# A change to a kernel

A Trainium2 kernel in raw Bass. Each change is traced through the code before it is run; then its result is given, and at the end why.

## The inputs

From the reference program:

~~~python
D_MODEL = 2048
BATCH = 1
SEQ = 256
DEPTH = 2
CHUNK = 64
N_A = DEPTH // 2
N_B = DEPTH - N_A
CONV_WIDTH = 31
SB_HEADS = 16
SB_HEAD_DIM = D_MODEL // SB_HEADS
Q_BLOCK = 128
PEER_HEADS = 8
N_KEYS = 128
N_EXPERTS = N_KEYS * N_KEYS
PEER_TOPK = 16
D_QUERY = 256
D_QHALF = D_QUERY // 2
TOKEN_BLOCK = 128
ALPHA = (2.0 * DEPTH) ** 0.25
DEEPNORM_BETA = (8.0 * DEPTH) ** -0.25
LN_EPS = 1e-5
kernel_name = "yoco_conformer_stickbreaking_peer"
_drawn_inputs = setup_inputs
def setup_inputs(seed: int = 0) -> dict:
    key = jax.random.key(seed)
    ks = jax.random.split(key, 20)
    D = D_MODEL
    f32 = jnp.float32
    nrm = lambda k, shape, scale: jax.random.normal(k, shape, f32) * scale
    return {
        "x": jax.random.normal(ks[0], (BATCH, SEQ, D), f32),
        "conv_w_in": nrm(ks[1], (N_A, D, 2 * D), D ** -0.5),
        "conv_b_in": nrm(ks[2], (N_A, 2 * D), 0.02),
        "conv_w_dw": nrm(ks[3], (N_A, CONV_WIDTH, 1, D), CONV_WIDTH ** -0.5),
        "conv_b_dw": nrm(ks[4], (N_A, D), 0.02),
        "conv_ln_g": 1.0 + nrm(ks[5], (N_A, D), 0.02),
        "conv_ln_b": nrm(ks[6], (N_A, D), 0.02),
        "conv_w_out": nrm(ks[7], (N_A, D, D), D ** -0.5 * DEEPNORM_BETA),
        "conv_b_out": nrm(ks[8], (N_A, D), 0.02),
        "attn_w_kv": jnp.concatenate([
            nrm(ks[9], (D, D), D ** -0.5),
            nrm(ks[10], (D, D), D ** -0.5 * DEEPNORM_BETA)], axis=1),
        "attn_w_q": nrm(ks[11], (N_B, D, D), D ** -0.5),
        "attn_w_o": nrm(ks[12], (N_B, D, D), D ** -0.5 * DEEPNORM_BETA),
        "peer_w_q": nrm(ks[13], (DEPTH, D, PEER_HEADS * D_QUERY), D ** -0.5),
        "peer_sub_keys": nrm(ks[14], (DEPTH, PEER_HEADS, 2, N_KEYS, D_QHALF), D_QHALF ** -0.5),
        "peer_u": nrm(ks[15], (DEPTH, N_EXPERTS, D), D ** -0.5),
        "peer_v": nrm(ks[16], (DEPTH, N_EXPERTS, D), DEEPNORM_BETA),
        "ln_g": 1.0 + nrm(ks[17], (DEPTH, 2, D), 0.02),
        "ln_b": nrm(ks[18], (DEPTH, 2, D), 0.02),
    }
def setup_inputs(seed=0):
    import zlib
    import numpy as np
    out = dict(_drawn_inputs(seed))
    spreads = {}
    factors = {}
    for name, (base, spread) in spreads.items():
        noise = np.random.default_rng([zlib.crc32(name.encode()), seed]).standard_normal(out[name].shape)
        drawn = base * np.exp(spread * noise) if base else spread * noise
        out[name] = __import__('jax').numpy.asarray(drawn.astype(out[name].dtype))
    for name, factor in factors.items():
        out[name] = (out[name] * factor).astype(out[name].dtype)
    return out
~~~

## The kernel

This version passes the check below. Parts that the changes do not touch are left out, as marked.

~~~python
from contextlib import ExitStack
import concourse.bass as bass
from concourse import mybir
F32 = mybir.dt.float32
F32R = mybir.dt.float32r
U32 = mybir.dt.uint32
F8 = mybir.dt.float8e4
ALU = mybir.AluOpType
ACT = mybir.ActivationFunctionType
AX_X = mybir.AxisListType.X
P = 128
LN_EPS = 1e-5
TOPK = 16
RING = 4
U_RING = 8
TURNED = (0, 4)
G_RING = 6
# ... lines 18 to 21 left out
FIRST_ADDS = 32
OPEN_GATHERS = 48
LAST = 6
DOUBLE = 2
# ... lines 26 to 35 left out
def build(nc, x, conv_w_in, conv_b_in, conv_w_dw, conv_b_dw, conv_ln_g, conv_ln_b, conv_w_out, conv_b_out,
          attn_w_kv, attn_w_q, attn_w_o, peer_w_q, peer_sub_keys, peer_u, peer_v, ln_g, ln_b, out):
    _, S, D = x.shape
    KC = D // P
    TB = S // P
    W = conv_w_dw.shape[1]
    PAD = W - 1
    HEADS = D // P
    LAYERS, PH, _, NKEY, DQ = peer_sub_keys.shape
    HC = PH * 2
    NEXP = peer_u.shape[1]
    SLOTS = PH * TOPK
    GROUPS = SLOTS // U_RING
    DOTTED = [s for s in range(U_RING) if s not in TURNED]
# ... lines 50 to 55 stand in the diff
    LOOP_ADDS = TILES // G_RING // 2 * 2 * G_RING
    V_COPIES = (LOOP_ADDS - OPEN_GATHERS) // G_RING
    ALPHA = (2.0 * LAYERS) ** 0.25
    SCALE = float(P) ** -0.5
    def head_at(h):
        return HEAD_STEPS * h + (PART_STEPS if h >= EARLY_HEADS else 0)
    def part_at(tb, half):
        n = 2 * tb + half
        return HEAD_STEPS * (PH if n else EARLY_HEADS) + PART_STEPS * n
    Q = D // 512
# ... lines 66 to 77 left out
    with ExitStack() as ctx:
# ... lines 79 to 82 left out
        ps = ctx.enter_context(nc.psum_tensor("ps", [P, 8, 512], F32))
# ... lines 84 to 106 left out
        index = sb("index", [P, TB, SLOTS], U32)
        index_v = sb("index_v", [P, TB, SLOTS], U32)
        gate = sb("gate", [P, TB, SLOTS])
        index_now = sb("index_now", [P, 2, U_RING], U32)
        index_add = sb("index_add", [P, 2, TB, G_RING // TB], U32)
        coef = sb("coef", [P, TB, SLOTS])
        logits = sb("logits", [P, PH, TOPK])
        row_j = sb("row_j", [P, 2, SLOTS], U32)
        row_f = sb("row_f", [P, 2, SLOTS])
        gsum = sb("gsum", [P, 2, PH])
        by_slot = sb("by_slot", [P, TB, 3, P])
        row_e = nc.alloc_sbuf_tensor_at("row_e", [P, TB, 2, SLOTS], F32, offset=vec_at)
# ... lines 119 to 130 left out
        open_weight = nc.alloc_sbuf_tensor_at("open_weight", [P, 2, P], F32, offset=taps_at)
# ... lines 132 to 171 left out
        hot = view(16384, SLOTS, TOPK)
# ... lines 173 to 184 left out
        u_row = [sem(f"u_row{i}") for i in range(U_RING)]
        open_row = [sem(f"open_row{i}") for i in range(OPEN_TILES)]
        g_row = [sem(f"g_row{i}") for i in range(G_RING)]
# ... lines 188 to 214 left out
        u_used = sem("u_used")
        dot_x_turned, dot_x_taken = sem("dot_x_turned"), sem("dot_x_taken")
        u_turned, u_taken = sem("u_turned"), sem("u_taken")
        h_steps, h_taken = sem("h_steps"), sem("h_taken")
        g_used, d_used = sem("g_used"), sem("d_used")
        dense_stats = sem("dense_stats")
        last_diag, last_sum = sem("last_diag"), sem("last_sum")
        gelu_done, coef_done = sem("gelu_done"), sem("coef_done")
# ... lines 223 to 226 left out
        open_diag = sem("open_diag")
# ... lines 228 to 257 left out
        def u_tile(s):
            m = (s + U_RING - OPEN_TILES) % U_RING
            return ring[:, m // 2, (m % 2) * D:(m % 2 + 1) * D]
        def first_tile(s):
            return ln_rows[:, s, :] if s < OPEN_TILES else u_tile(s)
        def first_row(s):
            return open_row[s] if s < OPEN_TILES else u_row[s]
        def row_at(layer, tb, s):
            return ((layer * TB + tb) * GROUPS + 1 - (layer + 1 if s < OPEN_TILES else 0)) * 16
        def first_at(layer, s):
            return (layer + 1) * 16 if s < OPEN_TILES else row_at(layer, 0, s)
        def turned_banks(h):
            return ps[:, Q + 2 * h:Q + 2 * h + 2, :].rearrange("p a (b c) -> p (a b) c", c=P)
        def add_tile(k):
            if k < 4:
                return work[:, 16384 + k * HALF:16384 + (k + 1) * HALF]
            return more_add[:, k - 4, :]
# ... lines 275 to 284 left out
        def last_weight(j):
            return work[:, 2 * HALF + j * P:2 * HALF + (j + 1) * P]
        def dense_bank(tb, q):
            return Q * tb + q
        def coef_bank(tb):
            return (Q + 2) * tb
        def mix_bank(tb, b):
# ... lines 292 to 297 stand in the diff
            return (c + 2) * CHUNK_STEPS if c < KC // 2 else (KC // 2 + 2) * CHUNK_STEPS + (c - KC // 2) * (CHUNK_STEPS - 1)
        block = ctx.enter_context(nc.Block())
        @block.sync
        def _(sp):
            for tb in range(TB):
                sp.dma_start(x_tok[:, tb, :], x[0, tb * P:(tb + 1) * P, :]).then_inc(x_loaded, 16)
            def by_columns(w):
                return w.rearrange("(c p) n -> p c n", p=P)
            def load_chan(w, n, col):
                sp.dma_start(panel_chan(n % RING), by_columns(w)[:, :, col:col + 256]).then_inc(panel[n % RING], 16)
            def load_rows(n):
                if n and n % 2 == 0:
                    sp.wait_ge(ln_steps[n - 1], norm_at(n - 1, TB))
                for i, w in enumerate((ln_g, ln_b)):
                    sp.dma_start(ln_rows[:, i, :], w[n // 2, n % 2:n % 2 + 1, :].partition_broadcast(P)) \
                      .then_inc(rows_loaded, 16)
            def load_keys(layer):
                sp.dma_start(sk_raw, peer_sub_keys[layer].rearrange("h c k d -> k (h c) d")).then_inc(sk_loaded, 16)
# ... lines 316 to 318 left out
            sp.dma_start(vec_raw[0:NB_IN, :], conv_b_in.rearrange("l (r p) -> (l r) p", p=P)).then_inc(vec_loaded, 16)
            for i, w in enumerate((conv_b_dw, conv_ln_g, conv_ln_b)):
                at = NB_IN + i * KC
                sp.dma_start(vec_raw[at:at + KC, :], w.rearrange("l (r p) -> (l r) p", p=P)).then_inc(vec_loaded, 16)
            taps_by_row = conv_w_dw.rearrange("l w o (c p) -> (l w o c) p", p=P)
            RT = W * KC // 4
            sp.dma_start(taps_raw[0:RT, :, :], taps_by_row.rearrange("(r q) p -> q r p", q=RT)).then_inc(vec_loaded, 16)
            sp.dma_start(bias_row, conv_b_out[0:1, :].partition_broadcast(P)).then_inc(bias_loaded, 16)
# ... lines 327 to 329 left out
            with sp.Fori(1, 2 * PANELS // RING) as i:
                for s in range(RING):
                    sp.wait_ge(proj, 2 * RING * i + (2 * s - 2 * RING + (2 if s % 2 else 3)))
                    sp.dma_start(panel_chan(s), by_columns(w_in)[:, :, bass.ds(i * 512 + ((s % 2) * D + (s // 2) * 256), 256)]) \
                      .then_inc(panel[s], 16)
            def load_split(w, n, p, token_major=False, col=0):
                local = n - P_OUT
                if local < 2:
                    sp.wait_ge(proj, IN_HALVES - 5 + local)
                elif n >= P_K + 2 or n < P_K:
                    sp.wait_ge(w_split, 2 * (local - 1))
# ... lines 341 to 344 left out
                sp.dma_start(to, src).then_inc(panel[local % 2], 16)
            for p in range(PANELS):
                load_split(conv_w_out[0], P_OUT + p, p, True)
                if p == 1:
                    load_rows(0)
            for p in range(PANELS):
                load_split(peer_w_q[0], P_WQ[0] + p, p)
# ... lines 352 to 359 stand in the diff
                    sp.wait_ge(set_weighed_pool, weighed)
                    sp.wait_ge(d_used, layer * NKEY + k + 1)
                    sp.dma_start(all_v[:, k, :], rows[k * P:(k + 1) * P, HALF:D]).then_inc(v_all[k], 16)
                with sp.Fori(1, full) as i:
                    for k in range(D_RING):
                        sp.wait_ge(d_used, i * D_RING + (layer * NKEY + k + 1))
                        sp.dma_start(all_v[:, k, :], rows[bass.ds(i * (D_RING * P) + k * P, P), HALF:D]).then_inc(v_all[k], 16)
                sp.wait_ge(mix_taken, 2 + BATCHES * TB * (layer + 1))
                for k in range(D_RING):
                    if k == 2:
                        sp.wait_ge(d_used, D_RING + layer * NKEY + 2 * HALF // P)
                    row = full * D_RING + k
                    sp.dma_start(last_row(k), rows[row * P:(row + 1) * P, HALF:D]).then_inc(v_last[k], 16)
                sp.wait_ge(d_used, D_RING + layer * NKEY + full * D_RING)
                load_rows(2 * layer + 1)
            load_v(0)
            sp.wait_ge(g_used, G_RING + ADDS - 1)
# ... lines 377 to 383 left out
            for p in range(PANELS):
                load_split(attn_w_o[0], P_O + p, p, True)
                if p == 2:
                    sp.wait_ge(o_split, HEADS)
# ... lines 388 to 391 left out
            for tb in range(TB):
                for half in range(2):
                    sp.wait_ge(ln_steps[3], row_done(3, tb, 2 * half + 1))
                    cols = slice(half * (D // 2), (half + 1) * (D // 2))
                    sp.dma_start(out[0, tb * P:(tb + 1) * P, cols], x_tok[:, tb, cols]).then_inc(stored, 16)
            sp.wait_ge(stored, 16 * TB * 2)
        @block.gpsimd
        def _(pool):
# ... lines 400 to 402 left out
            pool.iota(iota_i, pattern=[[1, P]], base=0, channel_multiplier=0).then_inc(consts, 1)
            pool.wait_ge(consts, 4)
            pool.affine_select(ident[:, :], ones[:, :], pattern=[[-1, P]], base=0, channel_multiplier=1,
                               compare_op=ALU.is_equal, fill=0.0).then_inc(consts, 1)
            pool.affine_select(tri[:, :], ones[:, :], pattern=[[-1, P]], base=0, channel_multiplier=1,
                               compare_op=ALU.is_ge, fill=0.0).then_inc(consts, 1)
            pool.affine_select(causal[:, :], ones[:, :], pattern=[[1, P]], base=0, channel_multiplier=-1,
# ... lines 410 to 413 left out
            def split_half(u):
# ... lines 415 to 417 left out
                for q in range(Q):
                    part = slice(q * 512, (q + 1) * 512) if whole else (slice(None), slice(q * Q, (q + 1) * Q))
# ... lines 420 to 424 left out
            for layer in range(LAYERS):
                pool.wait_ge(w_split, U_WQ[layer])
                def copy_numbers(half, tb, slots, copies):
                    pool.tensor_copy(index_now[:, half, :], index[:, tb, slots]).then_inc(index_copied, 1)
# ... lines 429 to 431 left out
                    pool.indirect_dma_start(
                        tile, None, u_tab, bass.IndirectOffsetOnAxis(ap=index_now[:, half, s:s + 1], axis=0)).then_inc(landed_in, 16)
                def gather_tile(half, s, turns, uses):
                    if s in TURNED:
                        pool.wait_ge(u_turned, turns + (2 * TURNED.index(s) + 2))
                    else:
                        pool.wait_ge(u_used, uses + (DOTTED.index(s) + 1))
# ... lines 439 to 445 stand in the diff
                        copy_numbers(half, tb, slice(slot, slot + U_RING), copies)
                    else:
                        copy_numbers(half, tb, bass.ds(i * (2 * U_RING) + slot, U_RING), i * 2 + copies)
# ... lines 449 to 456 stand in the diff
                        pool.wait_ge(route[layer], part_at(0, 0) + PART_INDEX)
                        copy_numbers(0, 0, slice(0, U_RING), layer * (TB * GROUPS + V_COPIES) + 1)
                        for s in range(2):
                            issue(first_tile(s), 0, s, first_row(s))
                    if u == HALVES - 2:
                        pool.wait_ge(w_split, U_WQ[layer] + HALVES - 2)
                        for s in range(2, 4):
# ... lines 464 to 468 left out
                for s in range(6, U_RING):
                    issue(first_tile(s), 0, s, first_row(s))
                gather_group(0, 1, 1, None, OPEN_TILES)
                with pool.Fori(0, GROUPS // 4 - 1) as i:
                    for half in range(2):
                        gather_group(0, 2 + half, half, i)
                for tb, part in ((0, 1), (1, 0), (1, 1)):
                    pool.wait_ge(route[layer], part_at(tb, part) + PART_INDEX)
                    with pool.Fori(0, GROUPS // 4) as i:
                        for half in range(2):
                            gather_group(tb, part * (GROUPS // 2) + half, half, i)
                per = G_RING // TB
                opened = OPEN_GATHERS // G_RING
                copied = layer * (TB * GROUPS + V_COPIES) + TB * GROUPS - opened
                def gather_add(n):
                    pool.wait_ge(g_used, layer * ADDS + n + 1)
                    pool.indirect_dma_start(
                        add_tile(n % G_RING), None, v_tab,
# ... lines 487 to 493 stand in the diff
                for r in range(ROUNDS):
                    for m in range(SETS // 2, SETS):
                        n = r * SETS + m
                        pool.wait_ge(set_used, layer * ROUNDS * SETS + n + 1)
                        pool.tensor_tensor(out=hot_set[:, m, 0, :, :], in0=hot_8[:, n * PAIR:(n + 1) * PAIR, :],
                                           in1=by_slot[:, 1, 2, n * PAIR:(n + 1) * PAIR].unsqueeze(2).to_broadcast([P, PAIR, P]),
                                           op=ALU.mult).then_inc(set_weighed_pool, 1)
                    for n in range(adds_by(r - 1), adds_by(r)):
                        gather_add(G_RING + n)
                for n in range(G_RING + FIRST_ADDS, OPEN_GATHERS):
                    gather_add(n)
                def gather_adds(half, first_slot, count, copies, n):
# ... lines 506 to 508 left out
                    for k in range(TB * count):
                        pool.wait_ge(g_used, n + k)
                        pool.sem_inc(pool_tick, 1)
                        pool.indirect_dma_start(
                            add_tile(k), None, v_tab,
                            bass.IndirectOffsetOnAxis(ap=index_add[:, half, k % TB, k // TB:k // TB + 1], axis=0)).then_inc(g_row[k], 16)
                with pool.Fori(opened // 2, LOOP_ADDS // (2 * G_RING)) as i:
                    for half in range(2):
                        gather_adds(half, bass.ds(i * (2 * per) + half * per, per), per, i * 2 + (copied + half + 1),
                                    i * (2 * G_RING) + (layer * ADDS + half * G_RING + 1))
                for n in range(LOOP_ADDS, TILES):
# ... lines 520 to 526 left out
        def _(pe):
            pe.sem_inc(d_used, D_RING)
            pe.sem_inc(u_turned, 2 * NT)
            pe.sem_inc(h_steps, 2)
# ... lines 531 to 542 left out
            def passes(k, u, hi, lo, cols, x_cols):
                for w, xx in ((w_hi, hi), (w_hi, lo), (w_lo, hi)):
                    yield half_as(w, u)[:, k, cols] if cols is not None else half_as(w, u), xx[:, k, x_cols]
            def multiply_chan(u, j, split_from=None):
                for k in range(KC):
                    if split_from is not None and k % 4 == 0:
                        pe.wait_ge(x_split, split_from + k // 4 + 1)
                    for t, (w, xx) in enumerate(passes(k, u, x_hi, x_lo, slice(0, P), slice(0, S))):
                        mm = pe.matmul(ps[:, j, 0:S], w, xx, start=(k == 0 and t == 0), stop=(k == KC - 1 and t == 2))
                mm.then_inc(proj, 1)
            def split_chan(u0, taken0, split_from):
                with pe.Fori(0, HALVES // 8) as i:
# ... lines 555 to 558 left out
            def split_tok(u0, hi, lo, ready, add, bank_free=None, taken=()):
                def multiply(k, tb):
                    for q in range(Q):
# ... lines 562 to 565 left out
                        if k == 0 and bank_free is not None:
                            bank_free(Q * tb + q)
                        for t, (w, xx) in enumerate(passes(k, u0 + k, hi, lo, None, slice(tb * P, (tb + 1) * P))):
                            mm = pe.matmul(ps[:, Q * tb + q, :], xx, w[:, q * 512:(q + 1) * 512],
                                           start=(not add and k == 0 and t == 0), stop=(k == KC - 1 and t == 2),
                                           skip_group_check=True)
# ... lines 572 to 581 left out
            def residual(tb, q):
                return pe.matmul(ps[:, Q * tb + q, :], alpha_ident[:, :], x_tok[:, tb, q * 512:(q + 1) * 512],
                                 start=True, stop=True, skip_group_check=True)
            pe.wait_ge(consts, 9)
            turn_x(0)
            def claim(tb, q):
                ident_16 = ident[:, :].bitcast(mybir.dt.bfloat16)
                pe.matmul(ps[:, Q * tb + q, :], ident_16[:, 0:P], ident_16.unsqueeze(1).to_broadcast([P, 2, 2 * P]),
                          start=True, stop=True, skip_group_check=True).then_inc(bank_claimed, 1)
            def biased(tb, q):
                pe.matmul(ps[:, Q * tb + q, :], ident[:, :], x_tok[:, tb, q * 512:(q + 1) * 512],
                          start=True, stop=True, skip_group_check=True)
# ... lines 594 to 604 left out
            def hidden(first, last):
                with pe.Fori(first, last) as i:
# ... lines 607 to 633 left out
            for n in range(KC):
# ... lines 635 to 638 left out
                mm = pe.matmul(ps[:, 7, 0:S], mean_ones, conv[:, n, :], start=(n == 0), stop=(n == KC - 1), skip_group_check=True)
# ... lines 640 to 642 left out
                mm = pe.matmul(ps[:, 6, 0:S], mean_ones, squares[:, n, :], start=(n == 0), stop=(n == KC - 1), skip_group_check=True)
# ... lines 644 to 651 left out
            def peer(layer):
# ... lines 653 to 669 left out
                def query_product(m, k, w, xx, start=False, stop=False):
                    return pe.matmul(ps[:, m % 8, 0:S], half_as(w, U_WQ[layer] + m)[:, k, :], xx[:, k, :], start=start, stop=stop,
                                     skip_group_check=True)
# ... lines 673 to 715 left out
                def turn_coef(tb):
                    pe.wait_ge(numbers_taken, (layer + 1) * TB)
                    pe.wait_ge(coef_done, layer * TB + tb + 1)
                    pe.transpose(ps[:, coef_bank(tb), 0:P], coef[:, tb, :], ident[:, :]).then_inc(slot_ready, 1)
                def mix_pair(i, step, off):
                    for b in range(2):
                        n = 2 * off + b + 1
                        pe.wait_ge(hot_ready, i * (2 * step) + (layer * BATCHES + n))
                        pe.wait_ge(mix_taken, i * (2 * step) + (layer * TB * BATCHES + n))
                        for k in range(BATCH):
                            mm = pe.matmul(ps[:, mix_bank(0, b), k * P:(k + 1) * P], hot_2[:, b, k, :], hot_1[:, b, k, :], start=True, stop=True)
                        mm.then_inc(mix_ready, 1)
                def mix_round(i):
                    for m in range(SETS):
                        at = layer * ROUNDS * SETS // 2 + m % 2 + 1
                        pe.wait_ge(set_weighed if m < SETS // 2 else set_weighed_pool, i * (SETS // 2) + at)
                        if m % 2 == 0:
                            pe.wait_ge(mix_taken, i * 2 + ((layer * TB + 1) * BATCHES + m // 2 + 1))
                            pe.wait_ge(set_made, i * 2 + (layer * ROUNDS * 2 + m // 2 + 1))
                        for k in range(PAIR):
                            at = (m % 2 * PAIR + k) * P
                            mm = pe.matmul(ps[:, mix_bank(1, m // 2), at:at + P], hot_set[:, m, 1, k, :], hot_set[:, m, 0, k, :], start=True, stop=True)
                        mm.then_inc(set_used, 1)
                def turn_dot_x(tb):
                    for h in range(2):
                        for c in range(KC // 2):
                            k = h * (KC // 2) + c
                            mm = pe.transpose(turned_banks(h)[:, c, :], x_tok[:, tb, k * P:(k + 1) * P], ident[:, :])
# ... lines 744 to 750 stand in the diff
                            pe.wait_ge(first_row(s), first_at(layer, s))
                        else:
                            pe.wait_ge(u_row[s], i * 16 + row_at(layer, tb, s))
                        for h in range(2):
                            pe.wait_ge(u_taken, i * (2 * NT) + (2 * n + h + 1))
                            for c in range(KC // 2):
                                k = h * (KC // 2) + c
                                mm = pe.transpose(turned_banks(h)[:, c, :], (first_tile if opening else u_tile)(s)[:, k * P:(k + 1) * P], ident[:, :])
                            mm.then_inc(u_turned, 1)
                        pe.wait_ge(h_taken, i * NT + (n + 1))
                        for h in range(2):
                            pe.wait_ge(u_taken, i * (2 * NT) + (2 * n + h + 3))
                            for c in range(KC // 2):
                                mm = pe.matmul(ps[:, 2 + e, 0:P], u_chan[:, h, c, :], x_dot[:, h * (KC // 2) + c, :],
                                               start=(h == 0 and c == 0), stop=(h == 1 and c == KC // 2 - 1), skip_group_check=True)
                            mm.then_inc(h_steps, 1)
                turn_dot_x(0)
                turned_dots(0, 0, True)
                with pe.Fori(1, GROUPS) as i:
                    turned_dots(0, i)
                turn_dot_x(1)
                turned_dots(1, 0)
                turn_numbers()
                turned_dots(1, 1)
                turn_coef(0)
                with pe.Fori(0, DOUBLE) as i:
# ... lines 777 to 803 stand in the diff
                    for q in range(Q // 2, Q):
                        residual(tb, q)
                def weigh(row, tile, tb):
                    for q in range(Q // 2, Q):
                        mm = pe.matmul(ps[:, dense_bank(tb, q), :], mix[tb][:, row, :], tile[:, q * 512 - HALF:(q + 1) * 512 - HALF],
                                       start=False, stop=True, skip_group_check=True)
                    return mm
# ... lines 811 to 822 left out
                pe.wait_ge(g_used, G_RING + layer * ADDS + TILES - LAST)
                for j in range(LAST // TB):
                    n = TILES - LAST + TB * j + 1
                    pe.wait_ge(last_diag, layer * (LAST // TB) + j + 1)
                    pe.wait_ge(g_row[n % G_RING], ((layer + 1) * -(-(TILES - n % G_RING) // G_RING)) * 16)
                    for q in range(Q // 2):
                        mm = pe.matmul(ps[:, Q + q, :], last_weight(j), add_tile(n % G_RING)[:, q * 512:(q + 1) * 512],
                                       start=False, stop=True, skip_group_check=True)
# ... lines 831 to 835 left out
            def open_o(k, bank):
                pe.wait_ge(w_split, U_O + k + 1)
                tb, q = bank // Q, bank % Q
                for w, xx in passes(k, U_O + k, o_hi, o_lo, None, slice(tb * P, (tb + 1) * P)):
                    pe.matmul(ps[:, bank, :], xx, w[:, q * 512:(q + 1) * 512], start=False, stop=False, skip_group_check=True)
            for t in range(-2, HEADS + 3):
# ... lines 842 to 875 left out
                if 0 <= t - 3:
# ... lines 877 to 881 left out
                    pe.matmul(ps[:, b, 0:S], v_tok[:, 0, h * P:(h + 1) * P], att[:, h % 5, 0:S],
                              start=True, stop=False, skip_group_check=True)
                    pe.matmul(ps[:, b, P:S], v_tok[:, 1, h * P:(h + 1) * P], att[:, h % 5, S:AW],
                              start=False, stop=True, skip_group_check=True).then_inc(o_ready, 1)
                if 0 <= t - 1 < HEADS:
# ... lines 887 to 891 left out
                    pe.matmul(ps[:, b, 0:S], tri[:, :], soft[:, h % 3, 0:S], start=True, stop=False, skip_group_check=True)
                    pe.matmul(ps[:, b, P:S], ones[:, :], soft[:, h % 3, S:AW], start=False, stop=True, skip_group_check=True)
                    pe.matmul(ps[:, b, S:AW], tri[:, :], soft[:, h % 3, S:AW], start=True, stop=True,
                              skip_group_check=True).then_inc(rest_ready, 1)
# ... lines 896 to 902 left out
        def _(act):
            act.sem_inc(chunk_taken, 8)
            act.sem_inc(mix_taken, 2)
            act.sem_inc(u_taken, 2)
# ... lines 907 to 950 left out
            with act.Fori(0, KC // 4 - 1) as i:
# ... lines 952 to 990 left out
            def peer(layer):
# ... lines 992 to 1020 left out
                    if m == 1:
                        take_keys()
                    if m == HALVES - 4:
                        exp_of(layer, 0, 0)
                take_scores(PH - 1)
                def take_numbers():
                    for tb in range(TB):
                        act.wait_ge(numbers_ready, layer * TB + tb + 1)
# ... lines 1029 to 1037 stand in the diff
                    act.activation(by_slot[:, tb, 2, :], ps[:, coef_bank(tb), 0:P], ACT.Copy).then_inc(slot_taken, 1)
                def take_pair(i, step, off, b):
                    act.wait_ge(mix_ready, i * (2 * step) + (layer * BATCHES + 2 * off + b + 1))
                    act.activation(mix[0][:, :, bass.ds(i * (2 * BATCH * step) + (2 * off + b) * BATCH, BATCH)],
                                   ps[:, mix_bank(0, b), :].rearrange("p (k a) -> p a k", k=BATCH), ACT.Copy).then_inc(mix_taken, 1)
                def take_round(i, b):
                    act.wait_ge(set_used, i * SETS + (SETS + layer * ROUNDS * SETS + 2 * b + 2))
                    act.activation(mix[1][:, :, bass.ds(i * (2 * BATCH) + b * BATCH, BATCH)],
                                   ps[:, mix_bank(1, b), :].rearrange("p (k a) -> p a k", k=BATCH), ACT.Copy).then_inc(mix_taken, 1)
                def weigh_hot(i, step, off, b):
                    for k in range(BATCH):
                        last = act.activation(hot_1[:, b, k, :], hot_1[:, b, k, :], ACT.Copy,
                                              scale=by_slot[:, 0, 2, bass.ds(i * (2 * BATCH * step) + ((2 * off + b) * BATCH + k), 1)])
                    last.then_inc(hot_ready, 1)
                def take_dot_x(tb):
                    for h in range(2):
                        act.wait_ge(dot_x_turned, 2 * (layer * TB + tb) + h + 1)
# ... lines 1055 to 1061 stand in the diff
                            act.wait_ge(h_steps, i * (2 * NT) + (2 * n + h + 1))
                            act.sem_inc(act_tick, 1)
                            act.activation(u_chan[:, h, :, :], turned_banks(h), ACT.Copy).then_inc(u_taken, 1)
                take_dot_x(0)
                with act.Fori(0, 4) as i:
                    take_turned(0, i)
                exp_of(layer, 0, 1)
                with act.Fori(4, 9) as i:
                    take_turned(0, i)
                exp_of(layer, 1, 0)
                with act.Fori(9, 12) as i:
                    take_turned(0, i)
                exp_of(layer, 1, 1)
                with act.Fori(12, GROUPS) as i:
# ... lines 1076 to 1085 left out
                def weigh_pair(i, step, off):
                    for b in range(2):
                        act.wait_ge(hot_made, i * (4 * step) + (made + 4 * off + 2 * b + 2))
                        weigh_hot(i, step, off, b)
                        if b:
                            take_pair(i, step, off, 0)
                    take_pair(i, step, off, 1)
                with act.Fori(0, DOUBLE) as i:
# ... lines 1094 to 1103 stand in the diff
                        act.wait_ge(g_used, G_RING + layer * ADDS + 2 * (i - 4) + 1)
                    elif layer:
                        act.wait_ge(g_used, G_RING + 2 * (ROUNDS - 4 + i) + 1)
                    act.activation(open_weight[:, i // 2 % 2, :], ident[:, :], ACT.Copy, scale=coef[:, 0, i:i + 1]).then_inc(open_diag, 1)
                act.wait_ge(coef_done, layer * TB + 1)
                for i in (0, 2):
                    open_diagonal(i)
# ... lines 1111 to 1114 left out
                def weigh_set(i, m):
                    act.wait_ge(set_used, i * SETS + (layer * ROUNDS * SETS + m + 1))
# ... lines 1117 to 1127 left out
                for i in range(ROUNDS):
# ... lines 1129 to 1131 left out
                take_round(ROUNDS - 1, 1)
                act.wait_ge(d_used, D_RING + layer * NKEY + (2 * HALF + LAST // TB * P) // P)
                for j in range(LAST // TB):
                    slot = (TILES - LAST + TB * j + 1) // TB
# ... lines 1136 to 1189 left out
        def _(dve):
            dve.sem_inc(u_used, ND)
            dve.sem_inc(h_taken, NT)
            dve.sem_inc(g_used, G_RING)
# ... lines 1194 to 1197 left out
            for tb in range(TB):
                for c in range(2):
                    cols = slice(c * HALF, (c + 1) * HALF)
# ... lines 1201 to 1233 left out
            def convolve(first, last):
                with dve.Fori(first, last) as i:
# ... lines 1236 to 1304 left out
            def norm(n, tb, wait_bank, between=None):
# ... lines 1306 to 1316 left out
                if between is not None:
                    between()
                dve.wait_ge(rows_loaded, 32 * (n + 1))
                for c in range(2):
                    cols = slice(c * HALF, (c + 1) * HALF)
# ... lines 1322 to 1327 left out
                for q in range(Q):
                    cols = slice(q * 512, (q + 1) * 512)
# ... lines 1330 to 1360 left out
            HH, HS = PH // 2, SLOTS // 2
            def part_numbers(layer, tb, half):
                done = route[layer]
                at = part_at(tb, half)
                heads, slots = slice(half * HH, (half + 1) * HH), slice(half * HS, (half + 1) * HS)
# ... lines 1366 to 1374 left out
                key_rows = slice(half * (HC // 2), (half + 1) * (HC // 2))
                dve.tensor_copy(key_f[:, key_rows, :], key_i[:, tb, key_rows, :]).then_inc(done, 1)
                dve.wait_ge(done, at + 6)
            def part_key(layer, tb, half, c):
                done = route[layer]
                at = part_at(tb, half) + 6 + 3 * c
                slots = slice(half * HS, (half + 1) * HS)
# ... lines 1382 to 1392 left out
            def part_index(layer, tb, half):
                done = route[layer]
                at = part_at(tb, half)
                heads, slots = slice(half * HH, (half + 1) * HH), slice(half * HS, (half + 1) * HS)
# ... lines 1397 to 1399 left out
                dve.tensor_scalar(index[:, tb, slots], row_f[:, 0, slots], float(layer * NEXP), None, ALU.add).then_inc(done, 1)
# ... lines 1401 to 1409 left out
            def x_low(n, tb):
                for j in range(Q):
                    b = Q * tb + j
                    dve.wait_ge(xt_taken, 8 * n + b + 1)
                    part = (slice(None), slice(4 * j, 4 * j + 4), slice(tb * P, (tb + 1) * P))
                    dve.tensor_tensor(out=x_lo[part], in0=ps[:, b, :].rearrange("p (a b) -> p a b", a=4),
                                      in1=x_hi[part].bitcast(F32), op=ALU.subtract).then_inc(x_split, 1)
            def peer(layer):
# ... lines 1418 to 1424 left out
                def mixer_sum(tb, q):
                    if q == 0 and tb == 0:
                        dve.wait_ge(g_used, G_RING + (layer + 1) * ADDS)
# ... lines 1428 to 1432 left out
                def dot(tb, tile, landed_in, landed_at, slot):
                    dve.wait_ge(landed_in, landed_at)
                    dve.scalar_tensor_tensor(out=tile, in0=tile, scalar=1.0, in1=x_tok[:, tb, :],
                                             op0=ALU.mult, op1=ALU.mult, accum_out=coef[:, tb, slot]).then_inc(u_used, 1)
                def take_dot(tb, e, steps, slot):
                    dve.wait_ge(h_steps, steps)
                    block = ps[:, 2 + e, 0:P]
# ... lines 1440 to 1446 stand in the diff
                                e = TURNED.index(s)
                                take_dot(tb, e, i * (2 * NT) + (2 * ((base - 1) * NT + e) + 4), bass.ds(i * U_RING + s - U_RING, 1))
                            else:
# ... lines 1450 to 1456 stand in the diff
                            if tb == 0:
                                dot(tb, first_tile(s), first_row(s), first_at(layer, s), slice(s, s + 1))
                            else:
                                dot(tb, u_tile(s), u_row[s], row_at(layer, tb, s), slice(s, s + 1))
                        elif tb:
                            last_dot(tb - 1, TURNED.index(s))
                def weights(tb):
                    dve.wait_ge(gelu_done, layer * TB + tb + 1)
                    dve.tensor_tensor(out=coef[:, tb, :], in0=coef[:, tb, :], in1=gate[:, tb, :], op=ALU.mult).then_inc(coef_done, 1)
                def add(landed_in, tile, tb, n, slot):
                    dve.wait_ge(landed_in, n[0])
                    dve.wait_ge(g_used, n[1])
                    dve.scalar_tensor_tensor(out=add_sum(tb), in0=tile, scalar=coef[:, tb, slot], in1=add_sum(tb),
                                             op0=ALU.mult, op1=ALU.add).then_inc(g_used, 1)
                def masks(b):
                    if layer or b:
                        dve.wait_ge(mix_ready, layer * BATCHES + b - 1)
                    if layer and b < 2:
                        dve.wait_ge(set_used, SETS + layer * ROUNDS * SETS)
# ... lines 1476 to 1479 left out
                def mask_round(r):
                    for m in range(0, SETS, 2):
                        n = r * SETS + m
                        t = n * PAIR
                        dve.wait_ge(set_used, layer * ROUNDS * SETS + n + 2)
# ... lines 1485 to 1505 left out
                opening_dots(0, RING, U_RING)
                route_pairs(layer, PH - 2)
                dots(0, 1, 2)
                route_keys(layer, PH - 1)
                dots(0, 2, 3)
                route_pairs(layer, PH - 1)
                dots(0, 3, 4)
                part_numbers(layer, 0, 1)
                part_key(layer, 0, 1, 0)
                dots(0, 4, 5)
                part_key(layer, 0, 1, 1)
                part_index(layer, 0, 1)
                dots(0, 5, 9)
                part_numbers(layer, 1, 0)
                part_key(layer, 1, 0, 0)
                dots(0, 9, 10)
                part_key(layer, 1, 0, 1)
                part_index(layer, 1, 0)
                dots(0, 10, 12)
                part_numbers(layer, 1, 1)
                part_key(layer, 1, 1, 0)
                dots(0, 12, 13)
                part_key(layer, 1, 1, 1)
                part_index(layer, 1, 1)
                dots(0, 13, GROUPS)
                opening_dots(1, 0, U_RING)
                weights(0)
                dots(1, 1, 2)
                dve.wait_ge(numbers_taken, layer * TB + 1)
                for p in range(BATCHES // 2):
                    masks(2 * p)
                    masks(2 * p + 1)
                    if p >= 2 * DOUBLE:
# ... lines 1539 to 1550 stand in the diff
                uses = [-(-(TILES - k) // G_RING) for k in range(G_RING)]
                def ring_add(n):
                    k = n % G_RING
                    add(g_row[k], add_tile(k), n % TB, ((layer * uses[k] + n // G_RING + 1) * 16, G_RING + layer * ADDS + n - 1),
                        slice(n // TB, n // TB + 1))
                for n in range(ROUNDS):
                    if n:
                        mask_round(n)
                    if n == 0:
                        dve.wait_ge(x_scaled, (layer + 1) * TB)
                    for m in range(adds_by(n - 1), adds_by(n)):
                        if m % 4 == 1:
                            dve.wait_ge(g_used, G_RING + layer * ADDS + m)
                        if m % 4:
                            ring_add(m)
                turns = (TILES - FIRST_ADDS) // G_RING - 1
                with dve.Fori(0, turns) as i:
                    for m in range(G_RING):
                        n = FIRST_ADDS + m
                        k = n % G_RING
                        add(g_row[k], add_tile(k), n % TB,
                            (i * 16 + (layer * uses[k] + n // G_RING + 1) * 16, i * G_RING + (G_RING + layer * ADDS + n - 1)),
                            bass.ds(i * (G_RING // TB) + n // TB, 1))
                for n in range(FIRST_ADDS + turns * G_RING, TILES - LAST):
# ... lines 1575 to 1584 left out
                for j in range(LAST // TB):
                    n = TILES - LAST + TB * j
                    k = n % G_RING
                    add(g_row[k], add_tile(k), 0, ((layer * uses[k] + n // G_RING + 1) * 16, G_RING + layer * ADDS + TILES - LAST + j),
                        slice(n // TB, n // TB + 1))
# ... lines 1590 to 1656 left out
~~~

## The check

Each version is built for the chip and then run in the instruction-level simulator with its race detector on. The run must end, and the outputs must be finite and agree with the reference within bounds. A version can fail by a data race, a semaphore race, a deadlock, NaN or inf, wrong values, a read of memory that it has not written, or a refusal by the build. The simulator fills memory that was never written with NaN and refuses most reads of bytes that still belong to an earlier tile. The race detector takes semaphore waits and drains, with what follows from them, as order. Queue order serves between TensorE's matmuls and transposes, except in the row-tile case below; on another engine it does not order a compute instruction's write after an earlier compute instruction's read, whatever the distance. It also counts as data races, when nothing orders them, two engines on one PSUM bank and 32-partition quadrant, reads included; two matmuls from different row tiles of one tiling mode into one bank and quadrant; and two Pool instructions in which different Q7 cores both read or both write the same 16 partitions, the cores being counted from each operand's start partition. A wait on an engine's compute instruction covers its earlier compute instructions. Most reads of SBUF or PSUM bytes last written under another tensor's name are refused, padding included.

## Change 1, to the kernel above

~~~diff
--- before.py
+++ after.py
@@ -50,6 +50,8 @@
     NT, ND = len(TURNED), len(DOTTED)
     HALF = D // 2
     TILES = TB * SLOTS
+    TURN_GROUPS = TB * GROUPS - 1
+    DOTS = TB * GROUPS * ND + NT
     ADDS = TILES - LAST // TB
     BATCHES = P // BATCH
     ROUNDS = P // (SETS * PAIR)
@@ -292,6 +294,10 @@
             return 2 * tb + b
         def adds_by(r):
             return 2 * (r + 1) + (r + 1) % 2
+        def turn_base(layer, tb):
+            return layer * TURN_GROUPS + tb * GROUPS
+        def dot_base(layer, tb):
+            return layer * DOTS + tb * GROUPS * ND
         def add_sum(tb):
             return ps[:, Q * tb:Q * tb + Q // 2, :].rearrange("p a b -> p (a b)")
         def tap_at(c):
@@ -352,8 +358,8 @@
             def load_v(layer):
                 rows = peer_v[layer]
                 full = NKEY // D_RING - 1
-                sp.wait_ge(u_used, (layer * TB * GROUPS + 1) * ND + 1)
-                sp.wait_ge(u_turned, (layer * TB * GROUPS + 1) * 2 * NT + 2)
+                sp.wait_ge(u_used, ND + dot_base(layer, 0) + 1)
+                sp.wait_ge(u_turned, (1 + turn_base(layer, 0)) * 2 * NT + 2)
                 for k in range(D_RING):
                     weighed = layer * ROUNDS * SETS // 2 + (k + 1) * (ROUNDS // D_RING) * SETS // 2
                     sp.wait_ge(set_weighed, weighed)
@@ -439,7 +445,8 @@
                     pool.sem_inc(pool_tick, 1)
                     issue(u_tile(s), half, s, u_row[s])
                 def gather_group(tb, group, half, i=None, first=0):
-                    n = (layer * TB + tb) * GROUPS + group
+                    turns = (turn_base(layer, tb) + group) * (2 * NT)
+                    uses = dot_base(layer, tb) + group * ND
                     copies = layer * (TB * GROUPS + V_COPIES) + tb * GROUPS + group + 1
                     slot = group * U_RING
                     if i is None:
@@ -449,8 +456,7 @@
                     for s in range(first):
                         issue(u_tile(s), half, s, u_row[s])
                     for s in range(first, U_RING):
-                        gather_tile(half, s, n * (2 * NT) if i is None else i * (4 * NT) + n * (2 * NT),
-                                    n * ND if i is None else i * (2 * ND) + n * ND)
+                        gather_tile(half, s, turns if i is None else i * (4 * NT) + turns, uses if i is None else i * (2 * ND) + uses)
                 for u in range(HALVES):
                     split_half(U_WQ[layer] + u)
                     if u == HALVES - 3:
@@ -487,7 +493,7 @@
                         bass.IndirectOffsetOnAxis(ap=index_v[:, n % TB, n // TB:n // TB + 1], axis=0)).then_inc(g_row[n % G_RING], 16)
                 for n in range(G_RING):
                     if n == 2:
-                        pool.wait_ge(h_steps, 2 + 2 * NT * GROUPS * TB * (layer + 1))
+                        pool.wait_ge(h_steps, 2 + 2 * NT * turn_base(layer + 1, 0))
                     gather_add(n)
                 pool.wait_ge(slot_taken, layer * TB + 2)
                 pool.wait_ge(stored_made, (layer + 1) * BATCHES)
@@ -744,7 +750,7 @@
                         mm.then_inc(dot_x_turned, 1)
                     pe.wait_ge(dot_x_taken, 2 * (layer * TB + tb + 1))
                 def turned_dots(tb, i, opening=False):
-                    base = (layer * TB + tb) * GROUPS
+                    base = turn_base(layer, tb)
                     for e, s in enumerate(TURNED):
                         n = base * NT + e
                         if opening:
@@ -777,27 +783,32 @@
                     for off in range(2):
                         mix_pair(i, 2, off)
                     turned_dots(1, i + 2)
-                with pe.Fori(2 * DOUBLE, GROUPS) as i:
+                with pe.Fori(2 * DOUBLE, GROUPS - 1) as i:
                     mix_pair(i, 1, 0)
                     turned_dots(1, i)
+                mix_pair(GROUPS - 1, 1, 0)
                 pe.wait_ge(mix_taken, 2 + BATCHES * (TB * layer + 1))
                 for q in range(Q // 2):
                     mm = residual(0, q)
                 mm.then_inc(x_scaled, 1)
-                turn_coef(1)
+                pe.wait_ge(u_taken, 2 + 2 * NT * turn_base(layer + 1, 0))
                 for q in range(Q // 2):
                     mm = residual(1, q)
                 mm.then_inc(x_scaled, 1)
+                def open_add(i):
+                    n = 2 * i
+                    pe.wait_ge(open_diag, layer * ROUNDS // 2 + i // 2 + 1)
+                    pe.wait_ge(g_row[n % G_RING], (layer * -(-(TILES - n % G_RING) // G_RING) + n // G_RING + 1) * 16)
+                    pe.wait_ge(g_used, G_RING + layer * ADDS + n)
+                    for q in range(Q // 2):
+                        mm = pe.matmul(ps[:, q, :], open_weight[:, i // 2 % 2, :], add_tile(n % G_RING)[:, q * 512:(q + 1) * 512],
+                                       start=False, stop=True, skip_group_check=True)
+                    mm.then_inc(g_used, 1)
+                open_add(0)
+                turn_coef(1)
                 for i in range(ROUNDS):
-                    if i % 2 == 0:
-                        n = 2 * i
-                        pe.wait_ge(open_diag, layer * ROUNDS // 2 + i // 2 + 1)
-                        pe.wait_ge(g_row[n % G_RING], (layer * -(-(TILES - n % G_RING) // G_RING) + n // G_RING + 1) * 16)
-                        pe.wait_ge(g_used, G_RING + layer * ADDS + n)
-                        for q in range(Q // 2):
-                            mm = pe.matmul(ps[:, q, :], open_weight[:, i // 2 % 2, :], add_tile(n % G_RING)[:, q * 512:(q + 1) * 512],
-                                           start=False, stop=True, skip_group_check=True)
-                        mm.then_inc(g_used, 1)
+                    if i and i % 2 == 0:
+                        open_add(i)
                     mix_round(i)
                 pe.wait_ge(mix_taken, 2 + BATCHES * TB * (layer + 1))
                 for tb in range(TB):
@@ -1029,9 +1040,8 @@
                         act.activation(by_slot[:, tb, 0:2, :], ps[:, tb, 0:2 * P].rearrange("p (a b) -> p a b", a=2), ACT.Copy) \
                            .then_inc(numbers_taken, 1)
                 def gelu_of(tb):
-                    n = layer * TB + tb
-                    act.wait_ge(u_used, ND * (1 + (n + 1) * GROUPS))
-                    act.wait_ge(h_taken, NT * (1 + (n + 1) * GROUPS))
+                    act.wait_ge(u_used, ND + (dot_base(layer + 1, 0) if tb else dot_base(layer, 1)))
+                    act.wait_ge(h_taken, NT * (1 + (turn_base(layer + 1, 0) if tb else turn_base(layer, 1))))
                     act.activation(coef[:, tb, :], coef[:, tb, :], ACT.Gelu).then_inc(gelu_done, 1)
                 def take_coef(tb):
                     act.wait_ge(slot_ready, layer * TB + tb + 1)
@@ -1055,7 +1065,7 @@
                         act.activation(x_dot[:, h * (KC // 2):(h + 1) * (KC // 2), :], turned_banks(h), ACT.Copy).then_inc(dot_x_taken, 1)
                 def take_turned(tb, i):
                     for e in range(NT):
-                        n = (layer * TB + tb) * GROUPS * NT + e
+                        n = turn_base(layer, tb) * NT + e
                         for h in range(2):
                             act.wait_ge(u_turned, i * (2 * NT) + (2 * NT + 2 * n + h + 1))
                             act.sem_inc(act_tick, 1)
@@ -1094,10 +1104,11 @@
                     for off in range(2):
                         weigh_pair(i, 2, off)
                     take_turned(1, i + 2)
-                with act.Fori(2 * DOUBLE, GROUPS) as i:
+                with act.Fori(2 * DOUBLE, GROUPS - 1) as i:
                     weigh_pair(i, 1, 0)
                     take_turned(1, i)
-                act.wait_ge(u_taken, 2 + (layer + 1) * 2 * NT * TB * GROUPS)
+                weigh_pair(GROUPS - 1, 1, 0)
+                act.wait_ge(u_taken, 2 + 2 * NT * turn_base(layer + 1, 0))
                 act.activation(ps[:, 7, 0:P], iota_f[:, :], ACT.Copy).then_inc(iota_copied, 1)
                 def open_diagonal(i):
                     if i >= 4:
@@ -1440,7 +1451,7 @@
                     dve.scalar_tensor_tensor(out=block, in0=block, scalar=1.0, in1=ident[:, :],
                                              op0=ALU.mult, op1=ALU.mult, accum_out=coef[:, tb, slot]).then_inc(h_taken, 1)
                 def dots(tb, first, last):
-                    base = (layer * TB + tb) * GROUPS
+                    base = turn_base(layer, tb)
                     with dve.Fori(first, last) as i:
                         for s in range(U_RING):
                             if s in TURNED:
@@ -1450,7 +1461,14 @@
                                 dot(tb, u_tile(s), u_row[s], i * 16 + row_at(layer, tb, s), bass.ds(i * U_RING + s, 1))
                 def last_dot(tb, e):
                     s = TURNED[e]
-                    take_dot(tb, e, 2 * (((layer * TB + tb + 1) * GROUPS - 1) * NT + e) + 4, slice(SLOTS - U_RING + s, SLOTS - U_RING + s + 1))
+                    take_dot(tb, e, 2 * ((turn_base(layer, tb + 1) - 1) * NT + e) + 4, slice(SLOTS - U_RING + s, SLOTS - U_RING + s + 1))
+                def closing_dots():
+                    i = GROUPS - 1
+                    for s in range(U_RING):
+                        if s in TURNED:
+                            e = TURNED.index(s)
+                            take_dot(1, e, 2 * ((turn_base(layer, 1) + i - 1) * NT + e) + 4, slice((i - 1) * U_RING + s, (i - 1) * U_RING + s + 1))
+                        dot(1, u_tile(s), u_row[s], i * 16 + row_at(layer, 1, s), slice(i * U_RING + s, i * U_RING + s + 1))
                 def opening_dots(tb, first, last):
                     for s in range(first, last):
                         if s not in TURNED:
@@ -1539,12 +1557,13 @@
                         if p == 2 * DOUBLE:
                             dve.wait_ge(numbers_taken, (layer + 1) * TB)
                         stored_masks(3 * (p - 2 * DOUBLE), 3 * (p - 2 * DOUBLE) + 3)
-                        dots(1, p, p + 1)
+                        if p < GROUPS - 1:
+                            dots(1, p, p + 1)
+                        else:
+                            closing_dots()
                     elif p % 2:
                         dots(1, 2 + p // 2, 3 + p // 2)
                 dve.wait_ge(mix_ready, (layer + 1) * BATCHES)
-                for e in range(NT):
-                    last_dot(1, e)
                 weights(1)
                 dve.wait_ge(iota_copied, layer + 1)
                 mask_round(0)
~~~

### Trace

1. The hunks in order.
 - Constants: TURN_GROUPS = 2·16−1 = 31, DOTS = 2·16·6+2 = 194 (GROUPS 16, NT 2, ND 6, Q 4).
 - Helpers `turn_base` and `dot_base`.
 - `load_v`: thresholds on `u_used` and `u_turned`.
 - `gather_group`: `turns` and `uses`. `gather_add` n == 2: threshold on `h_steps`.
 - PE `turned_dots`: base; the last loop stops at 15; `mix_pair(15)` is bare; a `u_taken` wait precedes `residual(1, q)`; `open_add(0)` precedes `turn_coef(1)`.
 - ACT `gelu_of`, `take_turned`, the last loop, `weigh_pair(15)`, the `u_taken` wait before the bank 7 write.
 - DVE `dots`, `last_dot`, new `closing_dots`, the trailing `last_dot(1, e)` removed.

2. Which tiles move? PE did groups 0..15 for tb 1. Now `turned_dots(1, 0)`, `(1, 1)`, then i+2 = 2, 3, then 4..14 make 15 groups. ACT's printed loops give 2, 3 and 4..14; its groups 0 and 1 lie in left-out lines that the diff does not alter. DVE: p = 1 and 3 give groups 2 and 3, p = 4..14 give 4..14, p = 15 is `closing_dots`, which dots all eight tiles of group 15. So a layer has 31 turned groups, and 16·6 + 15·6 + 8 = 194 dots. Both constants match the work.

3. `u_turned` starts at 4 and rises 4 per group. The gather of group (0,1,15) for slot 0 asks (16+15)·4+2 = 126; after group 14 of tb 1 has turned slot 0 the count is 4+30·4+2 = 126. In layer 1, group 1, slot 4 asks (31+1)·4+4 = 132 = 4+31·4+4. For `u_used`, slot 5 in that group asks 194+6+4 = 204, and 6+194+4 is the count after layer 1's fourth opening dot. A middle group, layer 0, tb 1, group 5, slot 1: 96+30+1 = 127 = 6+96+24+1. The counts agree. The two extra `u_used` increments come at the end of a layer, in slots no gather of that layer waits for.

4. `load_v`: layer 0 gives 7 and 6, the old values. Layer 1 gives 6+194+1 = 201 and 32·4+2 = 130, meaning slot 1 dotted and slot 0 turned in the opening group. Both are reached.

5. `turned_dots` in layer 1 opening: n = 62. `u_taken` ≥ 125+h; the count on entry is 2+124 = 126, so each half's previous read is done. `h_taken` ≥ 63 means the tile before last in that bank was read, 2+61. ACT: `u_turned` ≥ 4+2n+h+1 and `h_steps` ≥ 2n+h+1 follow the same n. Consistent on both sides.

6. Does DVE read the correct steps? In `closing_dots`, i = 15: 2·((16+14)·2+e)+4 = 124+2e; `h_steps` after tile e of group 14 is 2+30·4+2+2e = 124+2e. The coefficient column is 112+s, group 14's. The plain dots write columns 120..127. `last_dot(0, e)` gives 2·(15·2+e)+4 = 64+2e, matching 2+15·4+2+2e. Every column is written once.

7. The data of slots 0 and 4 in group 15: `dot` waits `u_row[s]` ≥ 15·16 + `row_at`. If slot 0 is an opening tile, that is (16+1−1)·16+240 = 31·16, groups 1..31; otherwise 32·16. This is the value PE waited for. The dot overwrites its own tile in place, as with the other slots, and no PE read of that tile follows in this layer.

8. `gelu_of(1)`: `u_used` ≥ 6+194 = 200 and `h_taken` ≥ 2·32 = 64. `h_taken` gets 32 for tb 0 (groups 0..14 in `dots`, 15 in `last_dot`) and 30 for tb 1, on top of 2: 64. `gelu_of(0)`: 102 and 34, met inside `opening_dots(1, ...)`. `weights(1)` waits for the gelu, so every coefficient precedes it.

9. Banks. `residual(1, q)` writes banks 4 and 5, which are `turned_banks(0)`. The old guard was `turn_coef(1)`; it is replaced by `u_taken` ≥ 2+4·31 = 126, and ACT's reads total 2+124, so all have finished. ACT's write of bank 7 waits the same value, which also means every transpose there is done. `turn_coef(1)` writes bank 6, likewise free. `mix_round` writes banks 2 and 3 where DVE's `take_dot` reads: it still comes after `turn_coef(1)`, whose `coef_done` follows `closing_dots`. `open_add(0)` touches only banks 0 and 1, after `residual(0, q)`, which waits for all 32 tb 0 `mix_taken`. The Trainium skill's PSUM page makes two engines in one bank and quadrant at once an error; no such pair is left open here.

10. Could the earlier `open_add(0)` deadlock or race? It needs `open_diag`, which ACT sends after `coef_done` ≥ layer·2+1, already given by `weights(0)`, and after `weigh_pair(15)`, which needs masks made before `closing_dots`. `g_row[0]` needs `gather_add(0)`, which comes before the pool's `h_steps` wait. Layer 1's `open_diagonal(0)` wait on `g_used` ≥ 6+24+1 = 31 is long met. `g_used` ≥ 6+layer·253 is met on entry, and DVE's first add waits for one more. The chain of `g_used` stays in order; PE can pass before DVE finishes.

11. `h_steps` at `gather_add(2)`: 2+4·31 = 126 is exact, reached once group 14's matmuls are done, so `u_chan` and `x_dot` have no later reader in this layer. The wait no longer says that PE has finished slots 0 and 4 of group 15. Could an add tile lie over them? Tiles 0..3 are `work[:, 16384 + k * HALF...]`; the place of `more_add` is in left-out lines, and nothing printed puts it on the ring. Later ring and `all_v` reuse goes through `set_weighed`, `set_weighed_pool` or the layer's tail, after `mask_round(0)`, which DVE issues after `weights(1)`.

12. New integer arguments: `weigh_pair(GROUPS - 1, 1, 0)` feeds `bass.ds` with a plain int, as `take_round(ROUNDS - 1, 1)` already does; columns 120..127 are in bounds. `dot` takes two SBUF tensors starting at partition 0, so VectorE's quadrant hazard does not arise.

13. The PE/ACT/DVE cycle at the end: masks 30 and 31, then `weigh_pair(15)`, `mix_pair(15)`, its takes, then the residuals. DVE's `closing_dots` needs only group 14's steps and group 15's gathers. No ring of waits forms.

14. Forecast: the counts, banks and order hold. The riskiest new access is `residual(1, q)` into banks 4 and 5 ahead of the coefficients, closed by `pe.wait_ge(u_taken, 2 + 2 * NT * turn_base(layer + 1, 0))`. The remaining doubt is the unprinted placement of `more_add`. A pass is expected.

Verdict before the run: it passes the check (chance of passing: 86 in 100).

### Result

The version failed with a data race.

~~~text
RaceCondition: Single-core race (core 0)
READ(coef) without proper synchronization with prior op WRITE(coef) which is DVE instruction #1304, but this READ is only synchronized with DVE instructions through #1303.
Prior Instruction I-16514 : DVE TensorTensor wait:S[gelu_done]>=2 out=[dt.float32@coef_set+128:[[256, 128], [1, 128]]] in=[dt.float32@coef_set+128:[[256, 128], [1, 128]], dt.float32@gate_set+128:[[256, 128], [1, 128]]] op=AluOpType.mult  update:S[coef_done]++1
Current Instruction I-16524 : DVE TensorScalarPtr wait:S[g_used]>=6 out=[dt.float32@ps_set+2048:[[4096, 128], [1, 1024]]] in=[dt.float32@work_set+17408:[[20480, 128], [1, 1024]], dt.float32@coef_set+128:[[256, 128], [1, 1]], dt.float32@ps_set+2048:[[4096, 128], [1, 1024]]] op0=AluOpType.mult reverse0=False op1=AluOpType.add reverse1=False apply_transpose=False is_tensor_scalar_addr=False is_scalar_tensor_tensor=True is_tensor_tensor_scan=False negate_second_output=False  update:S[g_used]++1
~~~

## Trying a fix

The read is `ring_add(1)`: its `g_used` wait of 6 is `G_RING + n - 1`, and it takes a scalar from `coef[:, 1]`. The unsynchronized write is the multiply in `weights(1)`, whose `coef_done` becomes 2. DVE never waits for that count itself. The order used to come through PE: `turn_coef(1)` waited for `coef_done`, then the opening matmul raised `g_used` to 7, for which DVE waits at `m % 4 == 1`; the second `x_scaled` also followed `turn_coef(1)`. Change 1 puts both `residual(1, q)` and `open_add(0)` ahead of `turn_coef(1)`, so neither carries the write any more, as step 10 half saw in "PE can pass before DVE finishes". DVE needs its own wait, `(layer + 1) * TB`, before its first ring add. There it covers every later add and leaves PE's new order alone.

~~~diff
--- before.py
+++ after.py
@@ -1578,4 +1578,5 @@
                     if n == 0:
                         dve.wait_ge(x_scaled, (layer + 1) * TB)
+                        dve.wait_ge(coef_done, (layer + 1) * TB)
                     for m in range(adds_by(n - 1), adds_by(n)):
                         if m % 4 == 1:
~~~

`coef_done` reaches 2 in layer 0 and 4 in layer 1 exactly when `weights(1)` completes, so the wait orders every ring add after both coefficient writes. The increments come from DVE instructions already issued, so no deadlock can arise, and later increments follow the wait. The remaining risk is another order that `turn_coef(1)` used to carry into `open_add(0)`, perhaps through an unprinted layout; banks 0, 1, 4 and 5 look covered. A pass is likely. Chance of passing: 85 in 100.

The patched version passed the check.

The run confirms that `dve.wait_ge(coef_done, (layer + 1) * TB)` closes the race; the patched version was not run on a chip. The patch cures the fault. PE keeps its new order, with `open_add(0)` and `residual(1, q)` ahead of `turn_coef(1)`; the added wait asks only for products that DVE's ring adds read. No other printed place needs mending.

## Why change 1 failed

The race detector takes semaphore waits, with what follows from them, as order; DVE's queue order did not serve for this read.

The Trainium skill's VectorE page reports stale scalars between consecutive DVE ops without a semaphore, but also that one intervening op removed this. `mask_round(0)` lies between, its vector operations in left-out lines, so harm on a chip is unclear (not run).

The trace in hindsight. Step 10 is where it went wrong. It took up "the earlier `open_add(0)`" and asked whether it could deadlock or race, but tested only what `open_add(0)` itself needs and the count order of `g_used`. It noted that "DVE's first add waits for one more", yet never asked what order that wait had carried while `open_add(0)` stood behind `turn_coef(1)`.

Step 9 wrote "The old guard was `turn_coef(1)`" and replaced it for the banks alone. Step 8 ended with "`weights(1)` waits for the gelu, so every coefficient precedes it", which covers the operands of the multiply and not the readers of its result.

Tracing the waits of `ring_add(1)` back through PE would have shown it: the first `open_diag` of a layer follows `act.wait_ge(coef_done, layer * TB + 1)`, one count short of the second token block's product.

Step 14 named the bank write as the riskiest access, and was wrong in that; its forecast that the order holds was wrong too. The counts in steps 3 and 6 hold.

To carry over. When a wait on one engine is moved behind that engine's semaphore increments, trace every waiter on those increments, including the engine that produced the data: its own later access to that data may have been ordered only through that detour.
